# A change to a kernel

A Trainium2 kernel in raw Bass. Each change is traced through the code before it is run; then its result is given, and at the end why.

## The inputs

From the reference program:

~~~python
D_MODEL = 1024
BATCH = 1
SEQ = 2048
DEPTH = 1
CHUNK = 64
RMS_EPS = 1e-6
GDN_HEADS = 8
GDN_DK = 128
GDN_DV = 128
GDN_CONV = 4
SWA_HEADS = 16
SWA_KV_HEADS = 2
SWA_HEAD_DIM = 64
SWA_WINDOW = 128
SWA_BAND_CHUNKS = SWA_WINDOW // CHUNK
REL_BUCKETS = 32
REL_MAX_DIST = 128
GDN_QK_W = GDN_HEADS * GDN_DK
GDN_V_W = GDN_HEADS * GDN_DV
GDN_CONV_CH = 2 * GDN_QK_W + GDN_V_W
SWA_Q_W = SWA_HEADS * SWA_HEAD_DIM
SWA_KV_W = SWA_KV_HEADS * SWA_HEAD_DIM
IN_SPLITS = (GDN_QK_W, GDN_QK_W, GDN_V_W, GDN_HEADS, GDN_HEADS, GDN_V_W,
             SWA_Q_W, SWA_KV_W, SWA_KV_W, SWA_Q_W, D_MODEL, D_MODEL)
D_IN = sum(IN_SPLITS)
SPLIT_POINTS = tuple(int(v) for v in np.cumsum(IN_SPLITS)[:-1])
kernel_name = "hybrid_gdn_swa_sink_gated_merge"
_drawn_inputs = setup_inputs
def setup_inputs(seed: int = 0) -> dict:
    key = jax.random.key(seed)
    ks = jax.random.split(key, 14)
    f32 = jnp.float32
    nrm = jax.random.normal
    x = nrm(ks[0], (BATCH, SEQ, D_MODEL), f32)
    norm_w = 1.0 + 0.02 * nrm(ks[1], (DEPTH, D_MODEL), f32)
    w_in = nrm(ks[2], (DEPTH, D_MODEL, D_IN), f32) * D_MODEL ** -0.5
    conv_w = nrm(ks[3], (DEPTH, GDN_CONV, GDN_CONV_CH), f32) * GDN_CONV ** -0.5
    a_log = jnp.log(jax.random.uniform(ks[4], (DEPTH, GDN_HEADS), f32, minval=1.0, maxval=16.0))
    dt = jnp.exp(jax.random.uniform(ks[5], (DEPTH, GDN_HEADS), f32,
                                    minval=math.log(1e-3), maxval=math.log(1e-1)))
    dt_bias = dt + jnp.log(-jnp.expm1(-dt))
    gdn_norm_w = 1.0 + 0.02 * nrm(ks[6], (DEPTH, GDN_DV), f32)
    attn_sinks = nrm(ks[7], (DEPTH, SWA_HEADS), f32)
    w_o_a = nrm(ks[8], (DEPTH, GDN_V_W, D_MODEL), f32) * GDN_V_W ** -0.5
    w_o_b = nrm(ks[9], (DEPTH, SWA_Q_W, D_MODEL), f32) * SWA_Q_W ** -0.5
    w_out = nrm(ks[10], (DEPTH, D_MODEL, D_MODEL), f32) * D_MODEL ** -0.5
    rel_bias = 0.5 * nrm(ks[11], (REL_BUCKETS, SWA_HEADS), f32)
    final_norm_w = 1.0 + 0.02 * nrm(ks[12], (D_MODEL,), f32)
    return {"x": x, "norm_w": norm_w, "w_in": w_in, "conv_w": conv_w, "a_log": a_log,
            "dt_bias": dt_bias, "gdn_norm_w": gdn_norm_w, "attn_sinks": attn_sinks,
            "w_o_a": w_o_a, "w_o_b": w_o_b, "w_out": w_out, "rel_bias": rel_bias,
            "final_norm_w": final_norm_w}
def setup_inputs(seed=0):
    import zlib
    import numpy as np
    out = dict(_drawn_inputs(seed))
    spreads = {}
    factors = {'norm_w': 4.999, 'gdn_norm_w': 8.0, 'attn_sinks': 8.0, 'final_norm_w': 2.887}
    for name, (base, spread) in spreads.items():
        noise = np.random.default_rng([zlib.crc32(name.encode()), seed]).standard_normal(out[name].shape)
        drawn = base * np.exp(spread * noise) if base else spread * noise
        out[name] = __import__('jax').numpy.asarray(drawn.astype(out[name].dtype))
    for name, factor in factors.items():
        out[name] = (out[name] * factor).astype(out[name].dtype)
    return out
~~~

## The kernel

This version passes the check below. Parts that the changes do not touch are left out, as marked.

~~~python
from contextlib import ExitStack
import numpy as np
import concourse.bass as bass
from concourse import mybir
P = 128
D = 1024
KT = D // P
SEQ = 2048
TB = 512
NB = SEQ // TB
NT = TB // P
H = 8
# ... lines 13 to 17 left out
EPS = 1e-6
# ... lines 19 to 23 left out
OUT_TILES = 8
# ... lines 25 to 32 left out
IDENT, UPTO, AFTER, NEGSTRICT, ONES = range(5)
G, BETA, EGC, EGL, ETAIL = range(5)
class Chain:
    def __init__(self, eng, sem, base):
        self.eng, self.sem, self.base, self.k = eng, sem, base, 0
# ... lines 38 to 45 left out
def build_program(nc, x, w_tiles, norm_w, gdn_norm_w, decay_bias, step_const, bias, final_w, masks, out):
    with ExitStack() as ctx:
        def sb(name, shape, dt=F32):
            return ctx.enter_context(nc.sbuf_tensor(name, shape, dt))
        def sem(name, n=None):
            if n is None:
                return ctx.enter_context(nc.semaphore(name))
            return [ctx.enter_context(nc.semaphore(f"{name}{i}")) for i in range(n)]
        hT_hi = sb("hT_hi", [P, KT, TB], F32R)
        hT_lo = sb("hT_lo", [P, KT, TB], F32R)
        oa_hi = sb("oa_hi", [P, H, TB], F32R)
        oa_lo = sb("oa_lo", [P, H, TB], F32R)
# ... lines 58 to 77 left out
        mk = sb("mk", [P, 5, P])
        fw = sb("fw", [P, D])
        bias_sb = sb("bias_sb", [P, 2, 2, P])
        stc = sb("stc", [P, 2, 3 * CONV + 1])
        nw = sb("nw", [P, KT])
# ... lines 83 to 86 left out
        pa = sb("pa", [P, 6, NT, H])
        sc_all = sb("sc_all", [P, 5, NT, H])
# ... lines 89 to 94 stand in the diff
        qo = sb("qo", [P, 2, NT])
        rqo = sb("rqo", [P, 2, NT])
# ... lines 97 to 110 left out
        x_sb = area1[:, :].rearrange("p (t c) -> p t c", t=NT)
        merged = area1[:, :].rearrange("p (c t) -> p c t", c=KT)
# ... lines 113 to 131 left out
        y_out = area2[:, 0:8 * TB].rearrange("p (t c) -> p t c", t=NT)
        junk2 = area2[:, 8 * TB:10 * TB]
        h32 = [scratch(10), scratch(11)]
# ... lines 135 to 139 left out
        bank = [ctx.enter_context(nc.psum_tensor(f"bank{i}", [P, TB], F32)) for i in range(8)]
# ... lines 141 to 149 left out
        z_read = sem("z_read", 2)
        x_landed = sem("x_landed")
        x_ssq = sem("x_ssq")
        x_mean = sem("x_mean")
        x_rstd = sem("x_rstd")
        x_normed = sem("x_normed")
        xt_done = sem("xt_done", 2)
        h32_ready = sem("h32_ready", 2)
        h_hi = sem("h_hi", 2)
        h_lo = sem("h_lo", 2)
# ... lines 160 to 168 left out
        g_ready = sem("g_ready")
        cums = sem("cums")
# ... lines 171 to 173 left out
        zraw_free = sem("zraw_free")
        tanh_z = sem("tanh_z", 5)
        silu_ready = sem("silu_ready", 3)
        head_dve_done = sem("head_dve_done")
# ... lines 178 to 215 left out
        ot_done = sem("ot_done")
# ... lines 217 to 223 left out
        pv_read = sem("pv_read", 2)
        merged_ready = sem("merged_ready")
# ... lines 226 to 231 stand in the diff
        y_rstd = sem("y_rstd")
        y_ready2 = sem("y_final")
        y_stored = sem("y_stored")
# ... lines 235 to 239 left out
        def _(sp):
            for s in range(2):
                sp.dma_start(w_raw[:, s, :], w_tiles[s]).then_inc(w_landed[s], 16)
            with sp.Fori(0, NB) as b:
                with sp.Fori(0, PAIRS) as u:
                    used = sp.snap(b * PAIRS + u + 1)
                    for s in range(2):
                        sp.wait_ge(hi_ready[s], used)
                        sp.wait_ge(lo_ready[s], used)
                        sp.dma_start(w_raw[:, s, :], w_tiles[bass.ds(u * 2 + (2 + s), 1)].rearrange("o p n -> p (o n)")
                                     ).then_inc(w_landed[s], 16)
        @block.gpsimd
        def _(pool):
            pool.memset(kb[:, :], 0.0).then_inc(zeroed, 1)
            pool.memset(vb[:, :], 0.0).then_inc(zeroed, 1)
            pool.memset(qbd[:, :, :, :], 0.0).then_inc(zeroed, 1)
# ... lines 256 to 262 stand in the diff
            def low_part(s, n):
                pool.wait_ge(hi_ready[s], n)
                pool.tensor_tensor(w_lo[:, s, :], w_raw[:, s, :], w_hi[:, s, :].bitcast(F32),
                                   ALU.subtract).then_inc(lo_ready[s], 1)
            def power(dst, src, n, src_ready, value, ready):
                pool.wait_ge(src_ready, value)
# ... lines 269 to 278 stand in the diff
                for k in range(HEAD_TILES):
                    low_part(k % 2, u0 + (k // 2 + 2))
                def decays(par, n1):
# ... lines 282 to 287 stand in the diff
                        tiles = iter(())
                    else:
                        tiles = iter([(k % 2, k // 2 + 2) for k in range(HEAD_TILES)])
                    def low(n):
                        for _ in range(n):
# ... lines 293 to 297 left out
                    pool.tensor_tensor(dec_n, dec, mk[:, NEGSTRICT:NEGSTRICT + 1, :].to_broadcast([P, NT, P]),
                                       ALU.mult).then_inc(decn_ready, 1)
# ... lines 300 to 316 left out
                with pool.Fori(0, H) as c:
                    u = pool.snap(b * PAIRS + c * (GATE_TILES // 2) + (PRO_TILES + H * HEAD_TILES) // 2)
                    for k in range(GATE_TILES):
# ... lines 320 to 326 stand in the diff
            act.dma_start(fw[:, :], final_w).then_inc(const_in, 16)
            act.dma_start(nw[:, :], norm_w).then_inc(const_in, 16)
# ... lines 329 to 331 left out
            def high_part(s, n, n16):
                act.wait_ge(w_landed[s], n16)
                act.activation(w_hi[:, s, :], w_raw[:, s, :], ACT.Copy).then_inc(hi_ready[s], 1)
# ... lines 335 to 337 left out
            for s in range(2):
                high_part(s, 1, 16)
# ... lines 340 to 360 stand in the diff
                    product(k, ub, ub16)
                    act.activation(dst[:, CH:CH + TB], bank[k][:, :], ACT.Copy).then_inc(z_read[k], 1)
                product(0, ub + 1, ub16 + 16)
                act.activation(ba_t, bank[0][:, :], ACT.Copy).then_inc(z_read[0], 1)
                product(1, ub + 1, ub16 + 16)
                act.activation(st4[:, 0:1], bank[1][:, 0:1], ACT.Copy).then_inc(z_read[1], 1)
                for v in range(2):
                    act.wait_ge(vwin_t[v], b1)
                    act.activation(vwin[:, v * NT:(v + 1) * NT, :], bch(2 + v), ACT.Copy).then_inc(vwin_ready, 1)
                act.wait_ge(pre_exp, b1)
                ch.inc(act.activation(pa[:, 2, :, :], ba[:, :, 0:H], ACT.Exp, scale=-1.0))
                act.activation(pa[:, 3, :, :], pa[:, 1, :, :], ACT.Exp).then_inc(exps, 1)
                act.wait_ge(sp_in, b1)
                act.activation(pa[:, 1, :, :], pa[:, 4, :, :], ACT.Ln).then_inc(lns, 1)
                act.wait_ge(cums, b1)
                act.activation(sc_all[:, EGC:ETAIL + 1, :, :].rearrange("p q t h -> p (q t h)"),
                               bank[5][:, 0:3 * NT * H], ACT.Exp).then_inc(ecums, 1)
                assert ch.k == ACT_PRO
                def project(par, n1, hh, u, u16, v):
                    act.wait_ge(head_dve_done, n1)
                    act.wait_ge(ot_done, n1)
# ... lines 382 to 385 left out
                    def conv_exp(i):
                        act.wait_ge(conv_ready[i], n1)
                        act.activation(ez[i % 2], qkv[:, par, i, :], ACT.Tanh, scale=0.5).then_inc(tanh_z[i], 1)
                    def conv_in(i):
                        product(i % 2, u + i // 2, u16 + (i // 2) * 16)
                        act.activation(zraw[:, i, CONV - 1:], bank[i % 2][:, :], ACT.Copy).then_inc(z_read[i % 2], 1)
                    act.wait_ge(zraw_free, n1)
                    conv_in(0)
                    yield
                    act.wait_ge(z_read[1], v)
# ... lines 396 to 399 left out
                    act.wait_ge(z_read[0], v)
# ... lines 401 to 407 left out
                    act.activation(qbd[DH:P, par, :, CH:P], zq[DH:P], ACT.Copy, scale=DH ** -0.5).then_inc(z_read[1], 1)
# ... lines 409 to 412 left out
                    for i in (3, 4):
# ... lines 414 to 416 left out
                        act.activation(ez[i % 2], bank[slot][:, :], ACT.Tanh, scale=0.5).then_inc(tanh_z[i], 1)
                        yield
                def head(par, n1, fill):
# ... lines 420 to 422 left out
                    def squares(dst, src, ready, i, junk):
                        act.wait_ge(tr_done[i], n1)
                        for t in range(NT):
                            ins = act.activation(junk[:, t, :], src[:, t, :], ACT.Square,
                                                 accum_out=dst[:, t:t + 1])
# ... lines 428 to 432 left out
                    def p_copy(l):
                        act.wait_ge(p_done, n7 + (l + 1))
                        act.activation(p_sb[l % 2], bch(5), ACT.Copy).then_inc(p_ready, 1)
                    def pt_copy(l):
# ... lines 437 to 439 left out
                        act.activation(pt_sb[l % 2], bch(6), ACT.Copy).then_inc(pt_ready, 1)
# ... lines 441 to 457 left out
                    def softmax_exp(g):
                        act.wait_ge(nmx_ready[g], n1)
                        for t in range(NT):
                            act.activation(lg[:, t, :], lg[:, t, :], ACT.Exp, bias=nmx[:, t:t + 1],
                                           accum_out=psum_row[:, t:t + 1])
                        act.activation(esink[:, :], nmx[:, :], ACT.Exp, bias=sink).then_inc(exp_ready[g], 1)
                    def probs_copy(g):
                        act.wait_ge(prt_done[g], n1)
                        act.activation(pts, bch(4), ACT.Copy).then_inc(pts_ready[g], 1)
                    p_copy(3)
                    pt_copy(3)
# ... lines 469 to 480 stand in the diff
                        act.activation(o1_sb[:, t % 2, :], bank[2][:, 0:P], ACT.Copy, scale=sc[:, EGC, t:t + 1]
                                       ).then_inc(o1_ready, 1)
                        act.wait_ge(y_done, n4 + (t + 1))
                        act.activation(y_sb[:, t % 2, :], bank[5][:, 0:P], ACT.Copy).then_inc(y_ready, 1)
                    def square_o(t):
                        act.wait_ge(o_ready, n4 + (t + 1))
                        ins = act.activation(tt_sb[1][:, t, :], o_sb[:, t, :], ACT.Square, accum_out=sso[:, t:t + 1])
# ... lines 488 to 499 stand in the diff
                    fill(9)
                def prepare(par, n1, hh):
                    u = act.snap(b * PAIRS + hh * (HEAD_TILES // 2) + (PRO_TILES // 2 + 1))
                    v = act.snap(b * EVACS + hh * (HEAD_TILES // 2) + (PRO_TILES // 2 + 1))
                    return project(par, n1, hh, u, act.snap(u * 16), v)
                def pair(first, h0, last):
                    for par in range(2):
                        n1 = act.snap(first + (par + 1))
                        gen = iter(()) if last and par else prepare(1 - par, act.snap(n1 + 1), act.snap(h0 + (par + 1)))
                        def fill(n):
                            for _ in range(n):
                                next(gen, None)
# ... lines 512 to 517 left out
                with act.Fori(0, KT) as c:
# ... lines 519 to 522 left out
                    act.wait_ge(z_read[1], v)
                    act.activation(ga, bank[0][:, :], ACT.Tanh, scale=0.5).then_inc(z_read[0], 1)
                    product(1, u, u16)
                    product(0, u + 1, u16 + 16)
                    act.activation(gb, bank[0][:, :], ACT.Tanh, scale=0.5).then_inc(z_read[0], 1)
                    product(1, u + 1, u16 + 16)
# ... lines 529 to 540 stand in the diff
            act.wait_ge(y_stored, NB * 16 + 1)
        @block.vector
        def _(dve):
            dve.wait_ge(const_in, 16 * 6)
            dve.wait_ge(zeroed, 6)
            dve.wait_ge(const_ready, 1)
            def copy(dst, src):
# ... lines 548 to 571 stand in the diff
                y = pa[:, 0, :, :]
                ch.link(dve.tensor_tensor(y, ba[:, :, H:2 * H], db[:, 1:2, :].to_broadcast([P, NT, H]), ALU.add))
                ch.link(dve.tensor_scalar(pa[:, 1, :, :], y, -1.0, None, ALU.mult))
                dve.tensor_tensor(pa[:, 1, :, :], pa[:, 1, :, :], y, ALU.min).then_inc(pre_exp, 1)
                dve.wait_ge(exps, b1)
                e, w = pa[:, 3, :, :], pa[:, 4, :, :]
                dve.tensor_scalar(w, e, 1.0, None, ALU.add).then_inc(sp_in, 1)
                dve.wait_ge(sp_in, b1)
# ... lines 580 to 587 left out
                dve.wait_ge(lns, b1)
                ch.link(dve.tensor_tensor(y, y, pa[:, 1, :, :], ALU.add))
                dve.tensor_tensor(sc_all[:, G, :, :], y, nea[:, None, :].to_broadcast([P, NT, H]), ALU.mult).then_inc(g_ready, 1)
                assert ch.k == DVE_PRO, ch.k
                def project(par, n1, hh, v):
                    ch = Chain(dve, dve_proj, dve.snap((n1 - 1) * DVE_PROJ))
                    def silu(i, z, dst, ready):
                        dve.wait_ge(tanh_z[i], n1)
                        dve.scalar_tensor_tensor(dst, ez[i % 2], 1.0, z, ALU.add, ALU.mult).then_inc(ready, 1)
                        yield
                    dve.wait_ge(head_dve_done, n1)
                    dve.wait_ge(ot_done, n1)
                    dve.wait_ge(ecums, b1)
# ... lines 601 to 604 left out
                    for i in range(3):
                        dve.wait_ge(z_read[i % 2], v + i // 2)
# ... lines 607 to 619 left out
                        if i == 2:
                            copy(hist[:, bass.ds(hh, 1), :, :].rearrange("p o i n -> p (o i) n"), zraw[:, :, TB:TB + CONV - 1]
                                 ).then_inc(zraw_free, 1)
                            dve.wait_ge(zraw_free, n1 + 1)
# ... lines 624 to 629 left out
                def head(par, n1, hh, fill):
# ... lines 631 to 634 left out
                    copy(s_cur[:, 0, :], s_all[:, bass.ds(hh, 1), :].rearrange("p o c -> p (o c)")).then_inc(s0_ready, 1)
# ... lines 636 to 638 left out
                    dve.tensor_scalar(ssk[:, :], ssq[:, 1, :], 4 * EPS, None, ALU.add).then_inc(ssk_ready, 1)
# ... lines 640 to 645 left out
                    dve.tensor_tensor(bj[:, :], rk2[:, :], sc[:, BETA, :], ALU.mult).then_inc(b_ready, 1)
                    dve.wait_ge(b_ready, n1)
                    dve.tensor_tensor(ksc[:, :], bj[:, :], sc[:, ETAIL, :], ALU.mult).then_inc(ksc_ready, 1)
# ... lines 649 to 665 left out
                    def add_tt(l):
                        dve.wait_ge(tt_ready, n7 + l)
                        dve.wait_ge(tt_done, n6 + l)
                        dve.tensor_tensor(tt_sb[l % 2], bch(7), tt_sb[(l - 1) % 2], ALU.add).then_inc(tt_ready, 1)
                    sink = stc[:, par, 3 * CONV:3 * CONV + 1]
                    def logits(g):
                        dve.wait_ge(lg_done[g], n1)
                        if g:
                            dve.wait_ge(prt_done[0], n1)
                            ch.inc(dve.tensor_tensor(lg, bch(3), bias_sb[:, par, 1:2, :].to_broadcast([P, NT, P]), ALU.add))
                        else:
                            dve.wait_ge(attn_ready, n1)
                            ch.inc(dve.tensor_tensor(lg[:, 0, :], bank[3][:, 0:P], bias_sb[:, par, 0, :], ALU.add))
                            ch.inc(dve.tensor_tensor(lg[:, 1:NT, :], bch(3)[:, 1:NT, :],
                                                     bias_sb[:, par, 1:2, :].to_broadcast([P, NT - 1, P]), ALU.add))
                        ch.sync()
                        ch.link(dve.tensor_reduce(mx[:, :], lg, AX, ALU.max))
                        dve.tensor_scalar(nmx[:, :], mx[:, :], sink, -1.0, ALU.max, ALU.mult).then_inc(nmx_ready[g], 1)
                    def quotient(g):
                        dve.wait_ge(exp_ready[g], n1)
                        ch.link(dve.tensor_tensor(den[:, :], psum_row[:, :], esink[:, :], ALU.add))
                        ch.link(dve.reciprocal(rden[:, :], den[:, :]))
                        dve.tensor_tensor(lg, lg, rden[:, :, None].to_broadcast([P, NT, P]), ALU.mult).then_inc(prob_ready[g], 1)
                    def gated(g):
                        dve.wait_ge(z_read[1], vz)
                        dve.wait_ge(pv_done[g], n1)
                        part = slice(g * NT * CH, (g + 1) * NT * CH)
                        for lo, hi in ((0, CH), (CH, P)):
                            zg = zb[lo:hi, par, part].rearrange("p (u t) -> p u t", u=NT)
                            ins = dve.tensor_tensor(zg, bch(3)[lo:hi, :, lo:hi], zg, ALU.mult)
                        ins.then_inc(pv_read[g], 1)
                    fill(2)
                    add_tt(1)
                    logits(0)
                    add_tt(2)
                    fill(1)
                    add_tt(3)
# ... lines 703 to 720 stand in the diff
                                                 ALU.mult, ALU.add).then_inc(s_ready, 1)
                        dve.wait_ge(ay_done, n4 + (t + 1))
# ... lines 723 to 733 stand in the diff
                        if t < NT - 1:
                            fill(1 if t else 2)
                    dve.wait_ge(s_ready, n4 + NT)
                    ch.inc(copy(s_all[:, bass.ds(hh, 1), :].rearrange("p o c -> p (o c)"), s_cur[:, 0, :]))
# ... lines 738 to 744 stand in the diff
                    fill(1)
                    dve.wait_ge(ot_done, n1 + 2)
                    dve.wait_ge(z_read[0], vz)
                    zat = za[:, par, :]
                    ch.link(dve.scalar_tensor_tensor(zat, bank[4][:, :], gnw[:, 0:1], zat, ALU.mult, ALU.mult))
                    oah = oa_hi[:, bass.ds(hh, 1), :].rearrange("p o t -> p (o t)")
                    ch.link(dve.tensor_scalar(oah, zat, 1.0, None, ALU.mult))
                    dve.tensor_tensor(oa_lo[:, bass.ds(hh, 1), :].rearrange("p o t -> p (o t)"), zat, oah.bitcast(F32), ALU.subtract
                                      ).then_inc(head_dve_done, 1)
                    fill(99)
                    assert ch.k == DVE_HEAD, ch.k
                def prepare(par, n1, hh):
                    v = dve.snap(b * EVACS + hh * (HEAD_TILES // 2) + (PRO_TILES // 2 + 2))
                    return project(par, n1, hh, v)
                def pair(first, h0, last):
                    for par in range(2):
                        n1 = dve.snap(first + (par + 1))
                        gen = iter(()) if last and par else prepare(1 - par, dve.snap(n1 + 1), dve.snap(h0 + (par + 1)))
                        def fill(n):
                            for _ in range(n):
                                next(gen, None)
# ... lines 766 to 771 left out
                with dve.Fori(0, KT) as c:
                    v = dve.snap(b * EVACS + c * 2 + ((PRO_TILES + H * HEAD_TILES) // 2 + 2))
                    u = dve.snap(b * PAIRS + c * 2 + ((PRO_TILES + H * HEAD_TILES) // 2 + 1))
                    dve.wait_ge(z_read[0], v)
                    dve.wait_ge(merged_ready, b * KT + c + 1)
                    dve.wait_ge(gemm_done[1], u)
                    dve.scalar_tensor_tensor(ma, ga, 1.0, bank[1][:, :], ALU.add, ALU.mult).then_inc(z_read[1], 1)
                    dve.wait_ge(z_read[1], v)
                    dve.wait_ge(z_read[0], v + 1)
                    dve.wait_ge(gemm_done[1], u + 1)
                    dve.scalar_tensor_tensor(mb, gb, 1.0, bank[1][:, :], ALU.add, ALU.mult).then_inc(z_read[1], 1)
                    dve.wait_ge(z_read[1], v + 1)
# ... lines 784 to 804 stand in the diff
        def _(pe):
            def split_mm(dst, a_hi, a_lo, b_hi, b_lo, first, last):
                pe.matmul(dst, a_hi, b_hi, start=first, stop=False)
                pe.matmul(dst, a_hi, b_lo, start=False, stop=False)
                return pe.matmul(dst, a_lo, b_hi, start=False, stop=last)
            def gemm_steps(s, n, read, v_hi, v_lo):
                pe.wait_ge(hi_ready[s], n)
                pe.wait_ge(lo_ready[s], n)
                pe.wait_ge(z_read[s], read)
                for k in range(KT):
                    c = slice(k * P, (k + 1) * P)
                    last = split_mm(bank[s][:, :], w_hi[:, s, c], w_lo[:, s, c], v_hi[:, k, :], v_lo[:, k, :], k == 0, k == KT - 1)
                    if k == KT - 1:
                        last.then_inc(gemm_done[s], 1)
                    yield
            def gemm(s, n, read, v_hi, v_lo):
                for _ in gemm_steps(s, n, read, v_hi, v_lo):
                    pass
# ... lines 823 to 842 stand in the diff
                gemm(0, u, v, hT_hi, hT_lo)
                gemm(1, u, v, hT_hi, hT_lo)
                gemm(0, u + 1, v + 1, hT_hi, hT_lo)
                pe.wait_ge(hi_ready[1], u + 1)
# ... lines 847 to 852 stand in the diff
                        ins = pe.transpose(bank[2 + g][:, t * P:(t + 1) * P], vb[:, c:c + P], ident)
                    ins.then_inc(vwin_t[g], 1)
                pe.wait_ge(z_read[0], v + 2)
# ... lines 856 to 866 stand in the diff
                def head(par, n1, fill):
                    n4, n6, n7 = (pe.snap((n1 - 1) * i) for i in (NT, LEVELS, LEVELS + 1))
                    q, k, vv = (qkv[:, par, i, :] for i in range(3))
                    def transposes(i, src):
                        pe.wait_ge(silu_ready[i], n1)
                        for t in range(NT):
                            ins = pe.transpose(bch(2 + i)[:, t, :], src[:, t * P:(t + 1) * P], ident)
# ... lines 874 to 884 left out
                    pe.wait_ge(head_dve_done, n1 + 1)
# ... lines 886 to 905 left out
                    def logits(g):
                        if g:
                            pe.wait_ge(pv_read[0], n1)
                        else:
                            pe.wait_ge(kd_ready, n1)
                        for t in range(NT):
                            cc = g * NT + t
                            ins = pe.matmul(bch(3)[:, t, :], qbd[:, par, cc, :], kb[:, cc * CH:cc * CH + P], start=True, stop=True)
                        ins.then_inc(lg_done[g], 1)
                    def probs(g):
                        pe.wait_ge(prob_ready[g], n1)
                        pe.wait_ge(vr_ready if g == 0 else pts_ready[0], n1)
                        for t in range(NT):
                            ins = pe.transpose(bch(4)[:, t, :], lg[:, t, :], ident)
                        ins.then_inc(prt_done[g], 1)
                    def values(g):
                        pe.wait_ge(vwin_ready, b1 * 2)
                        pe.wait_ge(pts_ready[g], n1)
                        for t in range(NT):
                            ins = pe.matmul(bch(3)[:, t, :], vwin[:, g * NT + t, :], pts[:, t, :], start=True, stop=True)
                        ins.then_inc(pv_done[g], 1)
# ... lines 927 to 933 left out
                    fill(1)
                    square(2)
                    accumulate(1)
                    logits(0)
                    fill(1)
                    square(3)
                    accumulate(2)
# ... lines 941 to 957 stand in the diff
                    for t in range(NT):
                        c = slice(t * P, (t + 1) * P)
                        pe.wait_ge(s_ready if t else s0_ready, n4 + t if t else n1)
                        pe.matmul(bank[5][:, 0:P], k[:, c], s_cur[:, t % 2, :], start=True, stop=True).then_inc(ks_done, 1)
# ... lines 962 to 964 left out
                            pe.wait_ge(ssq_ready[0], n1)
                        pe.matmul(bank[2][:, 0:P], q[:, c], s_cur[:, t % 2, :], start=True, stop=True).then_inc(qs_done, 1)
# ... lines 967 to 973 stand in the diff
                        pe.matmul(bank[6][:, 0:P], kd[:, t, :], y_sb[:, t % 2, :], start=True, stop=True).then_inc(ds_done, 1)
# ... lines 975 to 981 stand in the diff
                    pe.wait_ge(o1_ready, n4 + NT)
                    pe.wait_ge(pv_read[1], n1)
                    pe.wait_ge(pts_ready[1], n1)
                    pe.wait_ge(on_ready, n1)
                    for t in range(NT):
                        ins = pe.transpose(bch(4)[:, t, :], o_sb[:, t, :], ident)
                    ins.then_inc(ot_done, 1)
                def prepare(hh):
                    uu = pe.snap(b * PAIRS + hh * (HEAD_TILES // 2) + (PRO_TILES // 2 + 1))
                    vv = pe.snap(b * EVACS + hh * (HEAD_TILES // 2) + (PRO_TILES // 2 + 1))
                    return project(uu, vv)
                def pair(first, h0, last):
                    for par in range(2):
                        n1 = pe.snap(first + (par + 1))
                        gen = iter(()) if last and par else prepare(h0 + (par + 1))
                        def fill(n):
# ... lines 998 to 1005 stand in the diff
                with pe.Fori(0, KT) as c:
                    uu = pe.snap(b * PAIRS + c * 2 + ((PRO_TILES + H * HEAD_TILES) // 2 + 1))
                    vv = pe.snap(b * EVACS + c * 2 + ((PRO_TILES + H * HEAD_TILES) // 2 + 1))
                    pe.wait_ge(head_dve_done, b1 * H + 2)
                    gemm(0, uu, vv, hT_hi, hT_lo)
                    gemm(1, uu, vv, oa_hi, oa_lo)
                    gemm(0, uu + 1, vv + 1, hT_hi, hT_lo)
                    gemm(1, uu + 1, vv + 1, ob_hi, ob_lo)
                for s in range(2):
                    pe.wait_ge(z_read[s], b1 * EVACS + 1)
                for n in range(2):
                    for q in range(NT):
                        s = q % 2
# ... lines 1019 to 1024 stand in the diff
                                pe.wait_ge(m_lo[k], b1)
                        for t in range(NT):
                            for kk in range(2):
# ... lines 1028 to 1038 stand in the diff
    n = np.abs(rel)
    exact = nb // 2
    large = exact + (np.log(np.maximum(n, 1) / exact) / np.log(dist / exact) * (nb - exact)).astype(np.int32)
    return ((rel > 0) * nb + np.where(n < exact, n, np.minimum(large, nb - 1))).astype(np.int32)
def kernel(x, norm_w, w_in, conv_w, a_log, dt_bias, gdn_norm_w, attn_sinks, w_o_a, w_o_b, w_out, rel_bias, final_norm_w):
# ... lines 1044 to 1046 left out
        np.asarray(a) for a in (x, norm_w, w_in, conv_w, a_log, dt_bias, gdn_norm_w, attn_sinks, w_o_a, w_o_b, w_out,
                                rel_bias, final_norm_w))
# ... lines 1049 to 1073 left out
    full = full.reshape(2, H, CH, P).transpose(1, 0, 2, 3).reshape(H, P, P)
    bias = np.empty((NB, H, P, 2, P), f32)
    bias[:, :, :, 0] = full
    bias[:, :, :, 1] = full
    bias[0, :, :, 0, 0:CH] = NEG
    bias = bias.reshape(NB * H, P, 2, P)
# ... lines 1080 to 1087 stand in the diff
        "decay_bias": np.broadcast_to(np.stack([a_log[0], dt_bias[0]])[None], (P, 2, H)),
        "step_const": step_const,
        "bias": bias,
        "final_w": np.broadcast_to(final_norm_w[None], (P, D)),
# ... lines 1092 to 1104 left out
~~~

## The check

Each version is built for the chip and then run in the instruction-level simulator with its race detector on. The run must end, and the outputs must be finite and agree with the reference within bounds. A version can fail by a data race, a semaphore race, a deadlock, NaN or inf, wrong values, a read of memory that it has not written, or a refusal by the build. The simulator fills memory that was never written with NaN and refuses most reads of bytes that still belong to an earlier tile.

## Change 1, to the kernel above

~~~diff
--- before.py
+++ after.py
@@ -89,6 +89,7 @@
         scs = sb("scs", [P, 2, 5, NT])
         half = sb("half", [P, 8])
         st4 = sb("st4", [P, 12])
+        sty = sb("sty", [P, 12])
         ssq = sb("ssq", [P, 2, NT])
         ssk = sb("ssk", [P, NT])
         rk = sb("rk", [P, NT])
@@ -226,6 +227,7 @@
         m_hi = sem("m_hi", KT)
         m_lo = sem("m_lo", KT)
         x2_landed = sem("x2_landed")
+        res_half = sem("res_half")
         res_ready = sem("res_ready")
         y_ssq = sem("y_ssq")
         y_mean = sem("y_mean")
@@ -256,7 +258,7 @@
             pool.memset(s_all[:, :, :], 0.0).then_inc(zeroed, 1)
             pool.memset(hist[:, :, :, :], 0.0).then_inc(zeroed, 1)
             pool.memset(half[:, :], -0.5).then_inc(zeroed, 1)
-            for i, s in enumerate((*z_read, zraw_free, head_dve_done, head_dve_done, ot_done, ot_done, merged_ready, y_stored)):
+            for i, s in enumerate((*z_read, zraw_free, head_dve_done, head_dve_done, ot_done, ot_done, merged_ready, y_stored, res_ready)):
                 pool.memset(st4[:, i:i + 1], 0.0).then_inc(s, 1)
             pool.wait_ge(zeroed, 6)
             pool.wait_ge(const_in, 16 * 6)
@@ -269,10 +271,10 @@
                 pool.tensor_tensor(dst, src, half[:, 0:n], ALU.pow).then_inc(ready, 1)
             for s in range(2):
                 low_part(s, 1)
+            power(st4[:, 4:8], st4[:, 8:12], NT, x_mean, 1, x_rstd)
             with pool.Fori(0, NB) as b:
                 b1 = pool.snap(b + 1)
                 ub = pool.snap(b * PAIRS)
-                power(st4[:, 4:8], st4[:, 8:12], NT, x_mean, b1, x_rstd)
                 for k in range(PRO_TILES):
                     low_part(k % 2, ub + (k // 2 + 2))
                 u0 = pool.snap(b * PAIRS + PRO_TILES // 2)
@@ -282,6 +284,7 @@
                     pool.wait_ge(sc_ready, n1)
                     pool.tensor_tensor(g_up, mk[:, UPTO:UPTO + 1, :].to_broadcast([P, NT, P]),
                                        scs[:, par, G, :, None].to_broadcast([P, NT, P]), ALU.mult).then_inc(gup_ready, 1)
+                pool.wait_ge(y_stored, b * 16 + 1)
                 decays(0, pool.snap(b * H + 1))
                 def head(par, n1, u):
                     if u is None:
@@ -320,7 +323,9 @@
                         low_part(k % 2, u + (k // 2 + 2))
                 for k in range(OUT_TILES):
                     low_part(k % 2, ub + (PAIRS - OUT_TILES // 2 + k // 2 + 2))
-                power(st4[:, 4:8], st4[:, 8:12], NT, y_mean, b1, y_rstd)
+                    if k == 1:
+                        power(st4[:, 4:8], st4[:, 8:12], NT, x_mean, b1 + 1, x_rstd)
+                power(sty[:, 4:8], sty[:, 8:12], NT, y_mean, b1, y_rstd)
         @block.scalar
         def _(act):
             act.dma_start(mk[:, :, :], masks).then_inc(const_in, 16)
@@ -340,21 +345,26 @@
             act.wait_ge(const_in, 16 * 6)
             act.wait_ge(zeroed, 6)
             act.activation(nea[:, :], db[:, 0, :], ACT.Exp).then_inc(const_ready, 1)
+            def load_x(j):
+                act.dma_start(x_sb, x[bass.ds(j, 1)].rearrange("o p t c -> p (o t) c")).then_inc(x_landed, 16)
+            def square_x(j):
+                act.wait_ge(x_landed, (j + 1) * 16)
+                for t in range(NT):
+                    act.activation(junk2, x_sb[:, t, :], ACT.Square, accum_out=st4[:, t:t + 1]).then_inc(x_ssq, 1)
+                    act.wait_ge(x_ssq, j * NT + (t + 1))
+            def h_high(j, k):
+                r = k % 2
+                act.wait_ge(h32_ready[r], j * (KT // 2) + (k // 2 + 1))
+                act.activation(hT_hi[:, k, :], h32[r], ACT.Copy).then_inc(h_hi[r], 1)
+            load_x(0)
+            square_x(0)
+            for k in range(KT):
+                h_high(0, k)
             with act.Fori(0, NB) as b:
                 b1 = act.snap(b + 1)
                 ub = act.snap(b * PAIRS + 1)
                 ub16 = act.snap(b * (PAIRS * 16) + 16)
                 ch = Chain(act, act_pro, act.snap(b * ACT_PRO))
-                act.wait_ge(y_stored, b * 16 + 1)
-                act.dma_start(x_sb, x[bass.ds(b, 1)].rearrange("o p t c -> p (o t) c")).then_inc(x_landed, 16)
-                act.wait_ge(x_landed, b1 * 16)
-                for t in range(NT):
-                    act.activation(junk2, x_sb[:, t, :], ACT.Square, accum_out=st4[:, t:t + 1]).then_inc(x_ssq, 1)
-                    act.wait_ge(x_ssq, b * NT + (t + 1))
-                for k in range(KT):
-                    r = k % 2
-                    act.wait_ge(h32_ready[r], b * (KT // 2) + (k // 2 + 1))
-                    act.activation(hT_hi[:, k, :], h32[r], ACT.Copy).then_inc(h_hi[r], 1)
                 ch.inc(act.activation(kb[:, 0:CH], kb[:, TB:TB + CH], ACT.Copy))
                 ch.link(act.activation(vb[:, 0:CH], vb[:, TB:TB + CH], ACT.Copy))
                 for k, dst in enumerate((kb, vb)):
@@ -469,12 +479,11 @@
                     softmax_exp(0)
                     p_copy(4)
                     pt_copy(4)
-                    probs_copy(0)
-                    fill(1)
                     p_copy(5)
                     pt_copy(5)
+                    probs_copy(0)
+                    fill(1)
                     p_copy(6)
-                    softmax_exp(1)
                     fill(1)
                     def state(t):
                         act.wait_ge(qs_done, n4 + (t + 1))
@@ -488,12 +497,13 @@
                         if t == NT - 1:
                             ins.then_inc(sso_ready, 1)
                     state(0)
-                    probs_copy(1)
+                    softmax_exp(1)
                     state(1)
                     square_o(0)
-                    fill(2)
+                    probs_copy(1)
                     state(2)
                     square_o(1)
+                    fill(2)
                     state(3)
                     square_o(2)
                     square_o(3)
@@ -529,12 +539,21 @@
                 act.wait_ge(merged_ready, b1 * KT + 1)
                 act.dma_start(y_out, x[bass.ds(b, 1)].rearrange("o p t c -> p (o t) c")).then_inc(x2_landed, 16)
                 for k in range(KT):
-                    act.activation(hT_hi[:, k, :], merged[:, k, :], ACT.Copy, scale=0.5).then_inc(m_hi[k], 1)
+                    act.activation(oa_hi[:, k, :], merged[:, k, :], ACT.Copy, scale=0.5).then_inc(m_hi[k], 1)
+                act.wait_ge(m_hi[KT - 1], b1)
+                for k in range(KT):
+                    act.wait_ge(m_lo[k], b1)
+                load_x(b1)
                 for k in range(OUT_TILES):
                     product(k % 2, ub + (PAIRS - OUT_TILES // 2 + k // 2), ub16 + (PAIRS - OUT_TILES // 2 + k // 2) * 16)
-                act.wait_ge(res_ready, b1)
+                    if k == 1:
+                        square_x(b1)
+                    elif 3 <= k < OUT_TILES - 1:
+                        h_high(b1, 2 * k - 6)
+                        h_high(b1, 2 * k - 5)
+                act.wait_ge(res_ready, b1 + 1)
                 for t in range(NT):
-                    act.activation(junk2, y_out[:, t, :], ACT.Square, accum_out=st4[:, t:t + 1]).then_inc(y_ssq, 1)
+                    act.activation(junk2, y_out[:, t, :], ACT.Square, accum_out=sty[:, t:t + 1]).then_inc(y_ssq, 1)
                     act.wait_ge(y_ssq, b * NT + (t + 1))
                 act.wait_ge(y_ready2, b1)
                 act.dma_start(out[bass.ds(b, 1)].rearrange("o p t c -> p (o t) c"), y_out).then_inc(y_stored, 16)
@@ -548,24 +567,28 @@
                 return dve.tensor_scalar(dst, src, 1.0, None, ALU.mult)
             dve.tensor_scalar(nea[:, :], nea[:, :], -1.0, None, ALU.mult).then_inc(dve_init, 1)
             dve.wait_ge(dve_init, 1)
+            def norm_x(j):
+                dve.wait_ge(x_ssq, (j + 1) * NT)
+                dve.tensor_scalar(st4[:, 8:12], st4[:, 0:4], 1.0 / D, EPS, ALU.mult, ALU.add).then_inc(x_mean, 1)
+                dve.wait_ge(x_rstd, j + 1)
+                for t in range(NT):
+                    ins = dve.tensor_scalar(x_sb[:, t, :], x_sb[:, t, :], st4[:, 4 + t:5 + t], None, ALU.mult)
+                ins.then_inc(x_normed, 1)
+            def h_parts(j, k):
+                r = k % 2
+                kk = j * (KT // 2) + (k // 2 + 1)
+                dve.wait_ge(xt_done[r], kk)
+                if k >= 2:
+                    dve.wait_ge(h_lo[r], kk - 1)
+                dve.tensor_scalar(h32[r], bank[r][:, :], nw[:, k:k + 1], None, ALU.mult).then_inc(h32_ready[r], 1)
+                dve.wait_ge(h_hi[r], kk)
+                dve.tensor_tensor(hT_lo[:, k, :], h32[r], hT_hi[:, k, :].bitcast(F32), ALU.subtract).then_inc(h_lo[r], 1)
+            norm_x(0)
+            for k in range(KT):
+                h_parts(0, k)
             with dve.Fori(0, NB) as b:
                 b1 = dve.snap(b + 1)
                 ch = Chain(dve, dve_pro, dve.snap(b * DVE_PRO))
-                dve.wait_ge(x_ssq, b1 * NT)
-                dve.tensor_scalar(st4[:, 8:12], st4[:, 0:4], 1.0 / D, EPS, ALU.mult, ALU.add).then_inc(x_mean, 1)
-                dve.wait_ge(x_rstd, b1)
-                for t in range(NT):
-                    ins = dve.tensor_scalar(x_sb[:, t, :], x_sb[:, t, :], st4[:, 4 + t:5 + t], None, ALU.mult)
-                ins.then_inc(x_normed, 1)
-                for k in range(KT):
-                    r = k % 2
-                    kk = b * (KT // 2) + (k // 2 + 1)
-                    dve.wait_ge(xt_done[r], kk)
-                    if k >= 2:
-                        dve.wait_ge(h_lo[r], kk - 1)
-                    dve.tensor_scalar(h32[r], bank[r][:, :], nw[:, k:k + 1], None, ALU.mult).then_inc(h32_ready[r], 1)
-                    dve.wait_ge(h_hi[r], kk)
-                    dve.tensor_tensor(hT_lo[:, k, :], h32[r], hT_hi[:, k, :].bitcast(F32), ALU.subtract).then_inc(h_lo[r], 1)
                 dve.wait_ge(ba_done, b1)
                 ch.inc(dve.tensor_copy(ba[:, :, :], bch(4)[:, :, 0:2 * H]))
                 ch.sync()
@@ -703,18 +726,19 @@
                     quotient(0)
                     fill(1)
                     add_tt(4)
+                    add_tt(5)
                     gated(0)
-                    logits(1)
-                    fill(1)
-                    add_tt(5)
+                    fill(1)
                     add_tt(6)
-                    quotient(1)
                     dve.wait_ge(vr_ready, n1)
                     for t in range(NT):
                         dve.wait_ge(ks_done, n4 + (t + 1))
                         dve.scalar_tensor_tensor(r_sb[:, :], bank[5][:, 0:P], negc[:, t:t + 1], vr[:, t, :], ALU.mult, ALU.add
                                                  ).then_inc(r_ready, 1)
-                        fill(1)
+                        if t == 0:
+                            logits(1)
+                        else:
+                            fill(1)
                         dve.wait_ge(s_ready if t else s0_ready, n4 + t if t else n1)
                         dve.wait_ge(ds_done, n4 + (t + 1))
                         dve.scalar_tensor_tensor(s_cur[:, (t + 1) % 2, :], s_cur[:, t % 2, :], sc[:, EGL, t:t + 1], bank[6][:, 0:P],
@@ -723,11 +747,13 @@
                         dve.wait_ge(o1_ready, n4 + (t + 1))
                         dve.tensor_tensor(o_sb[:, t, :], bank[7][:, 0:P], o1_sb[:, t % 2, :], ALU.add).then_inc(o_ready, 1)
                         if t == 0:
+                            quotient(1)
+                        elif t == 1:
                             gated(1)
                             dve.wait_ge(pv_read[1], n1)
                             obh = ob_hi[:, bass.ds(hh, 1), :].rearrange("p o t -> p (o t)")
                             ch.inc(dve.tensor_scalar(obh, zb[:, par, :], 0.5, None, ALU.mult))
-                        elif t == 1:
+                        elif t == 2:
                             ch.sync()
                             ch.inc(dve.scalar_tensor_tensor(ob_lo[:, bass.ds(hh, 1), :].rearrange("p o t -> p (o t)"), zb[:, par, :], 0.5,
                                                             obh.bitcast(F32), ALU.mult, ALU.subtract))
@@ -738,7 +764,7 @@
                     dve.wait_ge(sso_ready, n1)
                     ch.link(dve.tensor_tensor(qo[:, 1, :], sso[:, :], iq2[:, :], ALU.mult))
                     dve.tensor_scalar(qo[:, 1, :], qo[:, 1, :], 1.0 / (P * P), EPS, ALU.mult, ALU.add).then_inc(qo_ready, 1)
-                    fill(1)
+                    fill(2)
                     dve.wait_ge(rqo_ready, n1)
                     ch.link(dve.scalar_tensor_tensor(fo[:, :], rqo[:, 0, :], 0.5 * float(P) ** -0.5, rqo[:, 1, :], ALU.mult, ALU.mult))
                     dve.tensor_tensor(o_sb, o_sb, fo[:, :, None].to_broadcast([P, NT, P]), ALU.mult).then_inc(on_ready, 1)
@@ -784,21 +810,25 @@
                     dve.tensor_tensor(merged[:, bass.ds(c, 1), :].rearrange("p o t -> p (o t)"), ma, mb, ALU.add).then_inc(merged_ready, 1)
                 for k in range(KT):
                     dve.wait_ge(m_hi[k], b1)
-                    dve.scalar_tensor_tensor(hT_lo[:, k, :], merged[:, k, :], 0.5, hT_hi[:, k, :].bitcast(F32), ALU.mult, ALU.subtract
+                    dve.scalar_tensor_tensor(oa_lo[:, k, :], merged[:, k, :], 0.5, oa_hi[:, k, :].bitcast(F32), ALU.mult, ALU.subtract
                                              ).then_inc(m_lo[k], 1)
+                norm_x(b1)
                 dve.wait_ge(x2_landed, b1 * 16)
                 for n in range(2):
+                    if n:
+                        for k in range(KT):
+                            h_parts(b1, k)
                     for s in range(2):
                         dve.wait_ge(gemm_done[s], b1 * PAIRS + (n - 1) * 2)
                     for t in range(NT):
                         half_row = y_out[:, t, n * TB:(n + 1) * TB]
                         ins = dve.tensor_tensor(half_row, bank[OUT_BANKS[n][t]][:, :], half_row, ALU.add)
-                ins.then_inc(res_ready, 1)
+                    ins.then_inc(res_ready if n else res_half, 1)
                 dve.wait_ge(y_ssq, b1 * NT)
-                dve.tensor_scalar(st4[:, 8:12], st4[:, 0:4], 1.0 / D, EPS, ALU.mult, ALU.add).then_inc(y_mean, 1)
+                dve.tensor_scalar(sty[:, 8:12], sty[:, 0:4], 1.0 / D, EPS, ALU.mult, ALU.add).then_inc(y_mean, 1)
                 dve.wait_ge(y_rstd, b1)
                 for t in range(NT):
-                    ins = dve.scalar_tensor_tensor(y_out[:, t, :], y_out[:, t, :], st4[:, 4 + t:5 + t], fw[:, :], ALU.mult, ALU.mult)
+                    ins = dve.scalar_tensor_tensor(y_out[:, t, :], y_out[:, t, :], sty[:, 4 + t:5 + t], fw[:, :], ALU.mult, ALU.mult)
                 ins.then_inc(y_ready2, 1)
                 dve.wait_ge(y_ready2, b1)
         @block.tensor
@@ -823,20 +853,20 @@
             pe.wait_ge(const_in, 16 * 6)
             pe.wait_ge(zeroed, 6)
             ident = mk[:, IDENT, :]
+            def transpose_x(j, k):
+                r = k % 2
+                if k >= 2:
+                    pe.wait_ge(h32_ready[r], j * (KT // 2) + k // 2)
+                for t in range(NT):
+                    ins = pe.transpose(bank[r][:, t * P:(t + 1) * P], x_sb[:, t, k * P:(k + 1) * P], ident)
+                ins.then_inc(xt_done[r], 1)
+            pe.wait_ge(x_normed, 1)
+            for k in range(KT):
+                transpose_x(0, k)
             with pe.Fori(0, NB) as b:
                 b1 = pe.snap(b + 1)
                 u = pe.snap(b * PAIRS + 1)
                 v = pe.snap(b * EVACS + 1)
-                pe.wait_ge(x_normed, b1)
-                for s in range(2):
-                    pe.wait_ge(z_read[s], v)
-                for k in range(KT):
-                    r = k % 2
-                    if k >= 2:
-                        pe.wait_ge(h32_ready[r], b * (KT // 2) + k // 2)
-                    for t in range(NT):
-                        ins = pe.transpose(bank[r][:, t * P:(t + 1) * P], x_sb[:, t, k * P:(k + 1) * P], ident)
-                    ins.then_inc(xt_done[r], 1)
                 for r in range(2):
                     pe.wait_ge(h_lo[r], b1 * (KT // 2))
                     pe.wait_ge(h_hi[r], b1 * (KT // 2))
@@ -847,6 +877,7 @@
                 pe.wait_ge(lo_ready[1], u + 1)
                 pe.wait_ge(z_read[1], v + 1)
                 pe.matmul(bank[1][:, :], w_hi[:, 1, 0:P], hT_hi[:, 0, :], start=True, stop=True).then_inc(gemm_done[1], 1)
+                pe.wait_ge(res_ready, b1)
                 for g in range(2):
                     for t in range(NT):
                         c = (g * NT + t) * CH
@@ -856,11 +887,12 @@
                 for t in range(NT):
                     ins = pe.transpose(bank[4][:, t * P:(t + 1) * P], ba_t[:, t * P:(t + 1) * P], ident)
                 ins.then_inc(ba_done, 1)
-                pe.wait_ge(g_ready, b1)
-                gs = sc_all[:, G, :, :].rearrange("p t h -> p (t h)")
-                for i, m in enumerate((UPTO, ONES, AFTER)):
-                    ins = pe.matmul(bank[5][:, i * NT * H:(i + 1) * NT * H], mk[:, m, :], gs, start=True, stop=True)
-                ins.then_inc(cums, 1)
+                def sum_decays():
+                    pe.wait_ge(g_ready, b1)
+                    gs = sc_all[:, G, :, :].rearrange("p t h -> p (t h)")
+                    for i, m in enumerate((UPTO, ONES, AFTER)):
+                        ins = pe.matmul(bank[5][:, i * NT * H:(i + 1) * NT * H], mk[:, m, :], gs, start=True, stop=True)
+                    ins.then_inc(cums, 1)
                 def project(u, v):
                     for k in range(HEAD_TILES):
                         yield from gemm_steps(k % 2, u + k // 2, v + k // 2, hT_hi, hT_lo)
@@ -941,17 +973,17 @@
                     fill(1)
                     square(4)
                     accumulate(3)
-                    probs(0)
                     fill(1)
                     square(5)
                     accumulate(4)
-                    values(0)
-                    fill(1)
-                    logits(1)
+                    probs(0)
+                    fill(1)
                     square(6)
                     accumulate(5)
+                    values(0)
                     fill(1)
                     accumulate(6)
+                    logits(1)
                     fill(1)
                     tt = tt_sb[LEVELS % 2]
                     pe.wait_ge(tt_ready, n7 + (LEVELS + 1))
@@ -967,7 +999,7 @@
                         fill(2)
                         pe.wait_ge(r_ready, n4 + (t + 1))
                         pe.matmul(bank[5][:, 0:P], tt[:, t, :], r_sb[:, :], start=True, stop=True).then_inc(y_done, 1)
-                        if t == 0:
+                        if t == 1:
                             probs(1)
                         fill(1)
                         pe.wait_ge(y_ready, n4 + (t + 1))
@@ -975,7 +1007,7 @@
                         if t:
                             pe.wait_ge(o_ready, n4 + t)
                         pe.matmul(bank[7][:, 0:P], attn[:, t, :], y_sb[:, t % 2, :], start=True, stop=True).then_inc(ay_done, 1)
-                        if t == 0:
+                        if t == 1:
                             values(1)
                         fill(1)
                     fill(99)
@@ -998,8 +1030,9 @@
                             for _ in range(n):
                                 next(gen, None)
                         head(par, n1, fill)
-                for _ in prepare(0):
-                    pass
+                for i, _ in enumerate(prepare(0)):
+                    if i == 2 * KT - 2:
+                        sum_decays()
                 with pe.Fori(0, H // 2 - 1) as hp:
                     pair(b * H + hp * 2, hp * 2, False)
                 pair(b * H + (H - 2), H - 2, True)
@@ -1019,6 +1052,8 @@
                         un = u + (PAIRS - OUT_TILES // 2 + n * 2 + q // 2)
                         pe.wait_ge(hi_ready[s], un)
                         pe.wait_ge(lo_ready[s], un)
+                        if n and q == 0:
+                            pe.wait_ge(res_half, b1)
                         if n == 0:
                             for k in (2 * q, 2 * q + 1):
                                 pe.wait_ge(m_hi[k], b1)
@@ -1028,11 +1063,15 @@
                                 k = 2 * q + kk
                                 c = slice(t * P, (t + 1) * P)
                                 wc = slice(kk * TB, (kk + 1) * TB)
-                                ins = split_mm(bank[OUT_BANKS[n][t]][:, :], hT_hi[:, k, c], hT_lo[:, k, c],
+                                ins = split_mm(bank[OUT_BANKS[n][t]][:, :], oa_hi[:, k, c], oa_lo[:, k, c],
                                                w_hi[:, s, wc], w_lo[:, s, wc], k == 0, k == KT - 1)
                         ins.then_inc(gemm_done[s], 1)
-                pe.wait_ge(res_ready, b1)
-OUT_BANKS = ((2, 3, 4, 5), (6, 7, 0, 1))
+                        if n:
+                            if q == 0:
+                                pe.wait_ge(x_normed, b1 + 1)
+                            transpose_x(b1, 2 * q)
+                            transpose_x(b1, 2 * q + 1)
+OUT_BANKS = ((2, 3, 4, 5), (6, 7, 2, 3))
 def relative_buckets():
     nb, dist = 16, 128
     rel = np.arange(2 * CH)[None, :] - CH - np.arange(CH)[:, None]
@@ -1080,8 +1119,9 @@
     i = np.arange(P)
     masks = np.stack([np.eye(P), i[:, None] <= i[None, :], i[:, None] > i[None, :], -1.0 * (i[:, None] < i[None, :]),
                       np.ones((P, P))]).astype(f32).transpose(1, 0, 2)
+    xb = x[0].reshape(NB, NT, P, D).transpose(0, 2, 1, 3)
     ins = {
-        "x": x[0].reshape(NB, NT, P, D).transpose(0, 2, 1, 3),
+        "x": np.concatenate([xb, xb[:1]]),
         "w_tiles": w_tiles,
         "norm_w": norm_w[0].reshape(KT, P).T,
         "gdn_norm_w": gdn_norm_w[0][:, None],
~~~

### Trace

1. The hunks in order:
- `sty` [P,12], 48 bytes per partition, is a new stats buffer for the output norm. `res_half` is a new semaphore.
- Pool: `res_ready` joins the seed loop, so `st4[:, 9:10]` is also memset. The x `power` is hoisted for block 0 and repeated after output tile 1. `wait_ge(y_stored, b*16+1)` comes before `decays`. The y `power` uses `sty`.
- Scalar: `load_x`, `square_x`, `h_high` are hoisted for block 0 and repeated in the output stage with b1. `wait_ge(y_stored, ...)` before the x load is removed. The head order of probs and softmax moves. The merged high part goes to `oa_hi`.
- Vector: `norm_x` and `h_parts` are hoisted likewise. Head order moves. The merged low part goes to `oa_lo`. `res_half` is signalled after n=0.
- Tensor: `transpose_x` is hoisted and interleaved with n=1. `sum_decays` moves into head 0's preparation. `OUT_BANKS` becomes (2,3,4,5),(6,7,2,3).
- Host: `x` gets a fifth block, a copy of block 0.

2. Seeds. The tuple has 2 + 1 + 2 + 2 + 1 + 1 + 1 = 10 entries, so columns 0 to 9 of `st4` are written, which fits in 12. Each memset is followed by its own increment: columns 0 and 1 to `z_read`, 2 to `zraw_free`, 3 and 4 to `head_dve_done`, 5 and 6 to `ot_done`, 7 to `merged_ready`, 8 to `y_stored`, 9 to `res_ready`.

3. What does Scalar wait on before its first write to `st4`? In the new code it issues the constant DMAs, runs `high_part(s, 1, 16)` (waits on `w_landed`), waits `const_in` 96 and `zeroed` 6, writes `nea`, then runs `load_x(0)` and `square_x(0)`. The latter waits `x_landed` 16 and executes `accum_out=st4[:, t:t + 1]` for t = 0 to 3. `zeroed` reaches 6 with kb, vb, qbd, s_all, hist and half, all issued before the `st4` loop. The constants and x come through DMAs that Scalar itself issues, so no increment in this chain comes after a memset of `st4`.

4. In the version before, the block began with `act.wait_ge(y_stored, b * 16 + 1)`, at b = 0 a wait for 1, given by the memset of column 8. That stood behind the memsets of columns 0 to 3 on Pool. The new Scalar code has no such wait before `square_x(0)`. The new `pool.wait_ge(y_stored, ...)` is on Pool itself and orders nothing for Scalar's `square_x(0)`. Are Pool's memsets of `st4[:, 0:1]` to `st4[:, 3:4]` then ordered against Scalar's accumulator writes to the same columns? No semaphore path exists in either direction. The Trainium skill says the engines are independent and that unsynchronised access to one memory is a hazard. This stays open as a fault.

5. Does Vector's side give any order? `norm_x(0)` waits `x_ssq` 4, then writes `st4[:, 8:12]` while Pool memsets columns 8 and 9. Its earlier waits are `const_in`, `zeroed`, `const_ready` and `dve_init`; none follows an `st4` memset. It also reads `st4[:, 0:4]`. Formerly it inherited the order through `x_ssq` from Scalar's wait. A second pair is therefore unordered. Pool's own `power` comes after these memsets in program order and cannot order them for Vector's earlier write. In time the memsets are tiny and x takes a 2 MiB DMA, so values would likely be right, but duration is not ordering.

6. Block 4. `load_x(b1)` at b = 3 reads x[4]; the host supplies five blocks. In bounds.

7. Area1 reuse. `merged` and `x_sb` alias. Scalar waits `m_hi[KT - 1]` and all `m_lo[k]` before `load_x(b1)`. Vector's reads of `merged` finish with `m_lo`, and Scalar's with the last `m_hi`. Closed.

8. Can the output pipeline lock? Tile 4 on Tensor needs `res_half`; Vector reaches it after `norm_x(b1)`, which needs `x_ssq` from `square_x` after `product(1)`, and `x_rstd` from Pool after low part 1. Those need only tiles 0 and 1. Tile 4's weights come from `product(2)`. At k = 3 Scalar prepares tile 5's weights in `product(3)` and then waits for h 0 and 1, transposed after tile 4. At k = 4 it prepares tile 6 and handles h 2 and 3, transposed after tile 5. At k = 6 tile 7 already has weights from `product(5)`; h 6 and 7 follow it. Vector does all `h_parts` before waiting on the n=1 gemms. No cycle.

9. Banks. Transposes use banks 0 and 1, gemms at n=1 use 6, 7, 2, 3. Overwriting 2 and 3 follows `res_half`, which is incremented after Vector's four reads at n=0. The next block's gemms in 0 and 1 wait `h_lo` and `h_hi` at b1*4: eight k over two slots is four each, so Vector's last reads are done. Banks 2 and up wait `res_ready` b1: at b = 0 the seed, at b = 1 value 2, seed plus one block. Scalar's `b1 + 1` is 2 at b = 0, the real result. Closed.

10. `sty`: Scalar writes columns 0 to 3 before `y_ssq`; Vector writes 8 to 11; Pool writes 4 to 7 after `y_mean`. Every read has its writer. `st4` in steady state: the dummy copy to column 0 follows a gemm behind `h_lo`, hence behind the norm. Closed.

11. `oa_hi` and `oa_lo` reuse: the merge conversion follows the last `merged_ready`, and Vector reached that after waiting `gemm_done[1]` at u + 1, past the oa gemm. Closed.

12. Area2: the store of `y_out` now overlaps the next block's start; there only Pool waits for `y_stored`. Whether Scalar or Vector write area2 before following `decays` rests on the left-out scratch map, so no finding.

13. Head order: `logits(1)` on Tensor overwrites bank 3 behind `pv_read[0]`, which `gated(0)` gives before Vector's state loop. `probs(1)` at t = 1 needs `prob_ready[1]` from `quotient(1)` at the end of Vector's t = 0, which needs Scalar's `softmax_exp(1)` after `state(0)`. `values(1)` at t = 1 needs `probs_copy(1)`, issued after `state(1)`; `state(1)` needs `y_done` at t = 1, issued before `probs(1)`. No cycle appears.

14. Weighing. The dataflow holds, but the removed Scalar wait was also what ordered the `st4` seed memsets before the first statistics. Columns 0 to 3 (Pool against Scalar) and 8 to 9 (Pool against Vector) are left with nothing between them on every schedule, at kernel start, ahead of any other possible trouble. The forecast is a data race reported on `st4`.

Verdict before the run: it fails with a data race (chance of passing: 8 in 100).

### Result

The version failed with a data race.

~~~text
RaceCondition: Single-core race (core 0)
WRITE(st4) without proper synchronization with prior op WRITE(st4) which is Pool instruction #11, but this WRITE is only synchronized with Pool instructions through #10.
Prior Instruction I-102 :  PL Memset out=[dt.float32@st4_set:[[12, 128], [1, 1]]] mode=Const constant=0  update:S[z_read0]++1
Current Instruction I-354 : ACT Activation wait:S[x_landed]>=16 out=[dt.float32@area2_set+4096:[[7680, 128], [1, 1024]], dt.float32@st4_set:[[12, 128], [1, 1]]] in=[dt.float32@area1_set:[[4096, 128], [1, 1024]], 0, 1, 0] func=ActivationFunctionType.Square  update:S[x_ssq]++1
~~~

## Trying a fix

Steps 3 to 5 found it: I-102 is Pool's `z_read0` seed memset of `st4`, and I-354 is the first `Square` in `square_x(0)`, waiting only for `x_landed` 16. Scalar must wait for the last seed, `res_ready`, because `y_stored` misses column 9.

~~~diff
--- before.py
+++ after.py
@@ -358,4 +358,5 @@
                 act.activation(hT_hi[:, k, :], h32[r], ACT.Copy).then_inc(h_hi[r], 1)
             load_x(0)
+            act.wait_ge(res_ready, 1)
             square_x(0)
             for k in range(KT):
~~~

The wait for `res_ready` 1 puts all ten seed memsets before Scalar's first write to `st4`, and `x_ssq` carries that order to Vector's write of columns 8 to 11. Pool issues the seeds before any wait on x, and Vector's later increments follow this wait, so neither a deadlock nor a semaphore race is expected. The remaining risk is area2, where the store of `y_out` overlaps the next block and the scratch map is left out. Chance of passing: 77 in 100.

The patched version passed the check.

The run confirms that one wait cures the race on `st4`, through Vector's `x_ssq` path too, and exposes no further fault; nothing ran on a chip. The wait gives up only the overlap of the first squares with the seed memsets, and `load_x(0)` stays ahead of it. "Scalar must wait for the last seed" is too strong: seeding through a buffer that nothing else touches would also do. No hunk is proven alone.

## Why change 1 failed

The rule comes from the message: a write must be synchronised with an earlier write by another engine to the same bytes. Before the change, `act.wait_ge(y_stored, b * 16 + 1)` stood ahead of the x load. At b = 0 only the seed memset of column 8 could give that 1, and it follows columns 0 to 3 on Pool.

The Trainium skill's architecture page calls unsynchronised access to one memory a real hazard. A late memset would zero a sum of squares. Whether it is ever late behind a 2 MiB load was not run, and harm on a chip is unsettled.

The trace in hindsight. Steps 3 and 4 decided it and hold: they find the unordered pair and the removed wait.

The second pair, in step 5 (Pool's columns 8 and 9 against Vector's `st4[:, 8:12]`), is likely real but was not reported, as the simulator stopped first. The patched version orders it too: `res_ready` 1 comes from the last memset, and Vector follows Scalar through `x_ssq`. The pass also shows that the simulator finds no fault in the points of steps 6 to 13. Step 12 left the scratch map open because those lines are left out. Step 8 rested partly on the unprinted body of `product`.

To carry over. When a block's first trip is hoisted ahead of a loop and a wait goes with it, check what else that wait ordered, including memsets that exist only to seed a semaphore but write a buffer in real use.
